# A change to a kernel

A Trainium2 kernel in raw Bass. Each change is traced through the code before it is run; then its result is given, and at the end why.

## The inputs

From the reference program:

~~~python
D_MODEL = 1024
BATCH = 1
SEQ = 512
DEPTH = 2
N_META = 16
BLOCK = 128
N_FRONT = BLOCK - N_META
ROPE_THETA = 500000.0
ROT_FRAC_DIV = 4
EPS = 1e-6
NEG_INF = -1e30
D_FF = 2816
DIFF_HEADS = 4
DIFF_HEAD_DIM = 64
DIFF_V_DIM = 2 * DIFF_HEAD_DIM
DIFF_EPS = 1e-5
MLA_HEADS = 4
MLA_NOPE = 128
MLA_ROPE = 64
MLA_V = 128
MLA_Q_RANK = 256
MLA_KV_RANK = 256
SWA_HEADS = 16
SWA_KV_HEADS = 2
SWA_GROUP = SWA_HEADS // SWA_KV_HEADS
SWA_HEAD_DIM = 64
WINDOW = 128
N_EVEN = (DEPTH + 1) // 2
N_ODD = DEPTH // 2
DIFF_QK_COLS = DIFF_HEADS * 2 * DIFF_HEAD_DIM
DIFF_V_COLS = DIFF_HEADS * DIFF_V_DIM
AB_SPLITS = (DIFF_QK_COLS,
             2 * DIFF_QK_COLS,
             2 * DIFF_QK_COLS + DIFF_V_COLS,
             2 * DIFF_QK_COLS + DIFF_V_COLS + MLA_Q_RANK,
             2 * DIFF_QK_COLS + DIFF_V_COLS + MLA_Q_RANK + MLA_KV_RANK)
AB_IN_COLS = AB_SPLITS[-1] + MLA_ROPE
AB_OUT_COLS = DIFF_V_COLS + MLA_HEADS * MLA_V
SWA_Q_COLS = SWA_HEADS * SWA_HEAD_DIM
~~~

The reference program's inputs, by name, type and shape:

~~~text
x: float32 [1, 512, 1024]
meta_tokens: float32 [16, 1024]
ffn1_norm: float32 [2, 1024]
ffn1_w_gate: float32 [2, 1024, 2816]
ffn1_w_up: float32 [2, 1024, 2816]
ffn1_w_down: float32 [2, 2816, 1024]
mix_norm: float32 [2, 1024]
ab_w_in: float32 [1, 1024, 2112]
diff_lambda_q1: float32 [1, 64]
diff_lambda_k1: float32 [1, 64]
diff_lambda_q2: float32 [1, 64]
diff_lambda_k2: float32 [1, 64]
diff_subln: float32 [1, 128]
mla_q_norm: float32 [1, 256]
mla_w_uq: float32 [1, 256, 768]
mla_kv_norm: float32 [1, 256]
mla_w_ukv: float32 [1, 256, 1024]
ab_w_out: float32 [1, 1024, 1024]
swa_w_qkv: float32 [1, 1024, 1280]
swa_b_qkv: float32 [1, 1280]
swa_sinks: float32 [1, 16]
swa_w_out: float32 [1, 1024, 1024]
swa_b_out: float32 [1, 1024]
ffn2_norm: float32 [2, 1024]
ffn2_w_gate: float32 [2, 1024, 2816]
ffn2_w_up: float32 [2, 1024, 2816]
ffn2_w_down: float32 [2, 2816, 1024]
final_norm: float32 [1024]
~~~

## The kernel

This version passes the check below. Parts that the changes do not touch are left out, as marked.

~~~python
from contextlib import ExitStack
import numpy as np
import concourse.bass as bass
from concourse import mybir
F32 = mybir.dt.float32
F32R = mybir.dt.float32r
BF16 = mybir.dt.bfloat16
ACT = mybir.ActivationFunctionType
ALU = mybir.AluOpType
AX = mybir.AxisListType
P = 128
D = 1024
KD = D // P
META = 16
SEQ = 512
T = META + SEQ
HALF_T = T // 2
F = 2816
FH = F // P // 2
EPS = 1e-6
DIFF_EPS = 1e-5
# ... lines 22 to 29 stand in the diff
C_QN, C_KVN, C_SUBLN = NORMS * KD, NORMS * KD + 2, NORMS * KD + 4
C_BQKV = C_SUBLN + 1
C_BOUT = C_BQKV + 10
N_PARAMS = C_BOUT + KD
N_ROW = 4 * 64 + SH
# ... lines 35 to 51 left out
ALL = Span(0)
OUT = Span(META)
class Tile:
    def __init__(self, kind, dst, index=0, k=KD, src="x", bias=None):
        self.kind, self.dst, self.index = kind, dst, index
        self.k, self.src, self.bias = k, src, bias
        self.jobs = []
        self.beats = None
class Item:
    def __init__(self, kind, i, hd, g, p):
        self.kind, self.i, self.hd, self.g, self.p = kind, i, hd, g, p
# ... lines 63 to 70 left out
        self.turns = [self.blocks[j:j + per] for j in range(0, len(self.blocks), per)]
# ... lines 72 to 74 left out
def ab_units():
    units = [[Tile("low_rank", "craw", i)] for i in range(4)]
# ... lines 77 to 87 left out
def swa_units():
    units = [[Tile("rope_p", "sk", bias=0)], [Tile("value", "sv", bias=1)]]
# ... lines 90 to 93 left out
def attention_items(which):
    items = []
    if which == "ab":
        for kind, g0 in (("mla", 0), ("diff", 5)):
            items += [Item(kind, i, hd, g0 + hd, i - 1) for hd in range(4) for i in range(1, 5)]
            items += [Item(kind, 0, hd, g0 + 4, hd) for hd in range(4)]
# ... lines 100 to 105 stand in the diff
    att = dict(n=0, x=0, t=0, mix=0, g=0)
    def units(kind, ks, tiles_each, **more):
        st = dict(kind=kind, u0=len(unit_k), o0=at["o"], **more)
# ... lines 109 to 114 left out
    def stats(span, sq):
        s = dict(span=span, a=at["a"], r=at["r"], sq=sq)
        at["a"] += 2
        at["r"] += 1
        return s
    def splits_h(st):
        at["norm"] += 1
# ... lines 122 to 127 stand in the diff
                  norm=at["norm"], span=span, stats=stats(span, at["sq"]) if first else None)
            st = units("dn", [FH] * KD, [1] * KD, k=FH, span=span, scale=0.5, weights="dn",
                       w0=(2 * n + half) * KD, act_lo=(2 * n + half + 1) * FH, last=False)
# ... lines 131 to 137 stand in the diff
            if t.bias is not None:
                at["bias"] += 1
                t.biased = at["bias"]
        for n, t in enumerate(flat):
# ... lines 142 to 162 left out
        items = attention_items(which)
        in_pair = [None, None]
        for m, it in enumerate(items):
            it.m, it.n = m, att["n"]
            att["n"] += 1
            pairs = (0, 1) if it.kind == "diff" else (m % 2,)
# ... lines 169 to 181 left out
            if it.kind == "mla" and m == 0:
                it.after = tiles["mv", 3], tiles["mqr", 1], tiles["mv", 3]
            elif it.kind == "diff" and it.i == 1:
                it.after = None, tiles["dk", it.hd], tiles["dv", it.hd]
            elif it.kind == "swa" and it.i == 1:
# ... lines 187 to 193 stand in the diff
        splits_h(st)
    ffn(0, ALL)
    projections("ab", ab_units())
    out_projection("abo", ALL, False)
# ... lines 198 to 202 left out
    stages.append(dict(kind="final", stats=stats(OUT, at["sq"])))
    return stages, unit_k, unit_last
def build(nc, x_t, w_gu, w_dn, w_ab, w_uq, w_ukv, w_abo, w_swa, w_swo, params, row, consts,
          tables, masks, out):
    stages, unit_k, unit_last = plan()
    ab, swa = (st for st in stages if st["kind"] == "proj")
    stats_of_ab = ab["stats"]["r"]
    ctx = ExitStack()
    with ctx:
        cursor = [(nc.sbuf_base + 31) // 32 * 32]
        def place(name, shape, dt, at=None):
# ... lines 214 to 218 left out
        ROW = T * 4
# ... lines 220 to 225 left out
        act_lo = place("act_lo", [P, FH, T], F32R)
        raw = place("raw", [P, 2, KT_MAX * P], F32)
        w_hi = place("w_hi", [P, 2, KT_MAX * P], F32R)
        w_lo = place("w_lo", [P, 2, KT_MAX * P], F32R)
# ... lines 230 to 237 left out
        rows = place("rows", [P, N_ROW], F32)
# ... lines 239 to 252 left out
        o_mse = place("o_mse", [P, 4], F32)
        o_rstd = place("o_rstd", [P, 4], F32)
        ident, rot_p, rot_m = con[:, 0:P], con[:, P:2 * P], con[:, 2 * P:3 * P]
        one_col, minus_half = con[:, 3 * P:3 * P + 1], con[:, 3 * P + 1:3 * P + 2]
# ... lines 257 to 268 left out
        att = [place(f"att{i}", [P, T], F32, at_att + i * ROW) for i in range(19)]
        mqn, mqr, mkn = att[9:13], att[13:15], att[15:19]
        kr = [(att[3], att[8])]
        dq = att[0:3] + att[15:16]
        dk = [(att[i], att[i + 1]) for i in (4, 6, 9, 11)]
        dv = place("dv", [P, 5, 512], F32, at_att + 19 * ROW)
        mv = place("mv", [P, 5, 512], F32, at_att + 19 * ROW + 10240)
        sq = place("sq", [P, 8, T], F32, at_att)
        sq = [sq[:, i, :] for i in range(8)]
        sk = [place("sk", [P, T], F32, at_att + 8 * ROW)]
        sv = place("sv", [P, 5, P], F32, at_att + 9 * ROW)
        pt_swa = place("pt_swa", [P, 2, 6 * P], F32, at_att + 9 * ROW + 5 * P * 4)
        e_win = place("e_win", [P, 2, 2, 3 * P], F32, at_att + 9 * ROW + 17 * P * 4)
        sk_win = place("sk_win", [P, 2, 4, 2 * P + META], F32, at_att + 9 * ROW + 29 * P * 4)
        dest = {"dq": dq, "dk": dk, "kr": kr, "mqn": mqn, "mqr": mqr, "mkn": mkn, "dv": dv,
# ... lines 284 to 295 left out
        o_nat = place("o_nat", [P, 512], F32, at_square_sum)
# ... lines 297 to 300 left out
        def sem(name):
            return ctx.enter_context(nc.semaphore(name))
        consts_in, tables_in, h_in = sem("consts_in"), sem("tables_in"), sem("h_in")
        landed = [sem("landed0"), sem("landed1")]
        hi_ready = sem("hi_ready")
        lo_ready = sem("lo_ready")
# ... lines 307 to 317 left out
        gated = sem("gated")
        act_hi_ready = sem("act_hi_ready")
        act_lo_ready = sem("act_lo_ready")
# ... lines 321 to 326 left out
        scores_full = sem("scores_full")
# ... lines 328 to 335 left out
        o_mean = sem("o_mean")
        o_rstd_ready = sem("o_rstd_ready")
        o_taken = sem("o_taken")
        o_ready = sem("o_ready")
        o_turned = sem("o_turned")
# ... lines 341 to 346 stand in the diff
            return 16 * (u // 2 + 1)
        block = ctx.enter_context(nc.Block())
        @block.sync
        def _(sp):
# ... lines 351 to 354 left out
            for u in range(2):
                sp.dma_start(raw[:, u, 0:KD * P], w_gu[u, :, :]).then_inc(landed[u], 16)
            sp.dma_start(con[:, :], consts).then_inc(consts_in, 16)
            sp.dma_start(mask_bf[:, :], masks).then_inc(consts_in, 16)
            sp.dma_start(rows[:, :], row.partition_broadcast(P)).then_inc(consts_in, 16)
            sp.dma_start(tab[:, :, :], tables).then_inc(tables_in, 16)
            sources = {"dn": w_dn, "abo": w_abo, "swo": w_swo}
            def load_pairs(src, w0, u0, k, first, last):
                with sp.Fori(first, last) as i:
                    for c in range(2):
                        sp.wait_ge(lo_ready, i * 2 + (u0 + c - 1))
                        sp.dma_start(raw[:, (u0 + c) % 2, 0:k * P],
                                     src[bass.ds(i * 2 + (w0 + c), 1), :, :].rearrange("a p n -> (a p) n")
                                     ).then_inc(landed[(u0 + c) % 2], 16)
            for st in stages:
# ... lines 370 to 375 left out
                elif st["kind"] == "proj":
                    u0 = st["u0"]
                    load_pairs(w_ab, 0, u0, KD, 0, 2)
                    for n, src in ((4, w_ab[4, :, :]), (5, w_uq[0, :, :]), (6, w_uq[1, :, :]),
                                   (7, w_ukv[0, :, :]), (8, w_ukv[1, :, :])):
                        sp.wait_ge(lo_ready, u0 + n - 1)
                        sp.dma_start(raw[:, (u0 + n) % 2, 0:unit_k[u0 + n] * P], src
                                     ).then_inc(landed[(u0 + n) % 2], 16)
                    load_pairs(w_ab, 5, u0 + 9, KD, 0, 6)
            for d in range(KD):
                sp.wait_ge(final_ready, d + 1)
                sp.dma_start(out[:, d, :], final[:, d, META:T]).then_inc(stored, 16)
            sp.wait_ge(stored, 16 * KD)
        @block.tensor
        def _(pe):
# ... lines 391 to 415 left out
            def gate_up(st):
                u0, o0, span, norm, s = st["u0"], st["o0"], st["span"], st["norm"], st["stats"]
                first = 0
                if s:
                    for c in range(2):
                        pe.wait_ge(lo_ready, u0 + c + 1)
                        if o0 + c >= 2:
                            pe.wait_ge(tile_out, o0 + c - 1)
                        for k in range(KD):
                            if c == 0:
                                pe.wait_ge(xg_lo_ready, KD * norm + k + 1)
# ... lines 427 to 434 left out
                with pe.Fori(first, FH) as f:
                    for c in range(2):
                        pe.wait_ge(lo_ready, f * 2 + (u0 + c + 1))
# ... lines 438 to 442 left out
            def down(st):
                u0, o0, span, nk = st["u0"], st["o0"], st["span"], st["k"]
                if st["act_lo"]:
                    pe.wait_ge(act_lo_ready, st["act_lo"] - 1)
                else:
                    pe.wait_ge(o_lo, st["o_lo"])
                with pe.Fori(0, KD // 2) as i:
                    for c in range(2):
                        pe.wait_ge(lo_ready, i * 2 + (u0 + c + 1))
                        pe.wait_ge(tile_out, i * 2 + (o0 + c - 1))
                        for k in range(nk):
                            if k == nk - 1 and c == 0 and st["act_lo"]:
                                pe.wait_ge(act_lo_ready, st["act_lo"])
# ... lines 456 to 458 left out
            def auxiliary(jobs, pair=None):
                for what, a, of in jobs:
# ... lines 461 to 464 left out
                    else:
                        if of.bias is None:
                            pe.wait_ge(tile_out, of.o + 1)
                        else:
                            pe.wait_ge(biased, of.biased)
# ... lines 470 to 482 left out
            def scores(it):
                q0 = TILE_START[it.i]
                if it.after:
                    plain, rope, value = it.after
                    if plain:
                        pe.wait_ge(tile_out, plain.o + 1)
                        pe.wait_ge(aux_out, plain.jobs[0][1] + 1)
                    pe.wait_ge(rope_done, rope.rope)
                    pe.wait_ge(aux_out, value.jobs[0][1] + 1)
                for c, (x, pair, before) in enumerate(it.sets):
# ... lines 493 to 518 left out
                    mm.then_inc(scores_full, 1)
            turn_free = []
            def turn_probabilities(it, part):
                if part == 0:
                    if it.kind == "diff":
                        pe.wait_ge(mix_ready, it.mix)
                    else:
                        pe.wait_ge(exp_done, it.sets[0][0] + 1)
                if turn_free:
                    pe.wait_ge(*turn_free.pop())
                for place_in_bank, (kv, _, col, _) in enumerate(it.turns[part]):
                    if it.kind == "swa":
                        src = e_win[:, it.m % 2, kv, col:col + P]
                    elif it.kind == "diff":
                        src = mix[:, it.m % 2, col:col + P]
                    else:
                        src = e_buf[it.m % 2][:, 0, col:col + P]
                    mm = pe.transpose(turn_ps[:, place_in_bank * P:(place_in_bank + 1) * P], src, ident)
                mm.then_inc(pt_full, 1)
                turn_free.append((pt_out, it.t0 + part + 1))
            def values(it):
                pe.wait_ge(pt_out, it.t_end)
                if it.p == 0 and it.g:
                    pe.wait_ge(o_taken, it.g)
                pt = (pt_swa if it.kind == "swa" else pt_ab)[:, it.m % 2, :]
                for kv in range(2 if it.kind == "swa" else 1):
                    blocks = [b for b in it.blocks if b[0] == kv]
                    for m, (_, pos, _, kt) in enumerate(blocks):
                        if it.kind == "swa":
                            to = value_ps[:, it.p * P + SD * kv:it.p * P + SD * (kv + 1)]
                            v = sv[:, kt, SD * kv:SD * (kv + 1)]
                        else:
                            to = value_ps[:, it.p * P:(it.p + 1) * P]
                            v = (dv if it.kind == "diff" else mv)[:, kt, it.hd * P:(it.hd + 1) * P]
                        mm = pe.matmul(to, pt[:, pos * P:(pos + 1) * P], v, start=m == 0,
                                       stop=m == len(blocks) - 1)
                mm.then_inc(pv_done, 1)
            def turn_output(it):
                if it.kind == "diff":
                    pe.wait_ge(o_ready, it.g - 4)
                else:
                    pe.wait_ge(o_taken, it.g + 1)
                pe.wait_ge(*turn_free.pop())
                for b in range(4):
# ... lines 563 to 583 stand in the diff
                    blk = 0
                    for t in its_tiles:
                        if t.beats is None:
                            pe.wait_ge(tile_out, t.o - 1)
                            pair = tiles_ps[t.o % 2]
                        else:
                            pe.wait_ge(tile_out, t.o)
                            if n and st["flat"][n - 1].beats is not None:
                                pe.wait_ge(aux_out, st["flat"][n - 1].jobs[-1][1] + 1)
# ... lines 593 to 598 left out
                        for k in range(t.k):
                            if n == 0:
                                pe.wait_ge(xg_lo_ready, KD * st["norm"] + k + 1)
# ... lines 602 to 604 left out
                            if k == (t.k - 1) // 2:
                                if n == 1:
                                    stats_spread(s["a"] + 1, ALL, s["r"])
# ... lines 608 to 630 stand in the diff
                elif st["kind"] == "dn":
                    down(st)
                elif st["kind"] == "proj":
                    projections(st)
# ... lines 635 to 639 left out
        def _(act):
            def split_hi(u, k, i=0):
# ... lines 642 to 644 left out
                act.activation(w_hi[:, u % 2, 0:k * P], raw[:, u % 2, 0:k * P], ACT.Copy
                               ).then_inc(hi_ready, 1)
            def residual_hi(norm, d, span):
                row = h[:, bass.ds(d, 1), span.first:T].rearrange("p a n -> p (a n)")
                act.activation(xg_hi[:, bass.ds(d, 1), span.first:T].rearrange("p a n -> p (a n)"), row,
                               ACT.Copy, scale=par[:, bass.ds(d + norm * KD, 1)]).then_inc(xg_hi_ready, 1)
# ... lines 651 to 661 left out
            def gate_up(st):
                u0, o0, f0 = st["u0"], st["o0"], st["f0"]
                span = st["span"]
                def feature(f, i, ks):
# ... lines 666 to 670 left out
                    act.wait_ge(gated, i + (f0 + 1))
# ... lines 672 to 677 left out
            def down(st):
                u0, o0, span = st["u0"], st["o0"], st["span"]
# ... lines 680 to 690 left out
            def exponentials(it):
                for c, (x, pair, _) in enumerate(it.sets):
# ... lines 693 to 709 left out
                    else:
                        k = 2 * it.p + c
                        e = e_buf[c if it.kind == "diff" else it.m % 2][:, 0, :]
                        if len(it.chunks) == 1:
                            dst, src = e[:, 0:it.width], slot[:, 0, 0:it.width]
                        else:
                            dst = e[:, 0:it.width].rearrange("p (c n) -> p c n", c=2)
# ... lines 717 to 723 left out
            def copy_probabilities(it, part):
                pt = (pt_swa if it.kind == "swa" else pt_ab)[:, it.m % 2, :]
                if part == 0 and it.before[2]:
                    act.wait_ge(pv_done, it.before[2].n + 1)
                act.wait_ge(pt_full, it.t0 + part + 1)
                pos, nb = it.turns[part][0][1], len(it.turns[part])
                act.activation(pt[:, pos * P:(pos + nb) * P], turn_ps[:, 0:nb * P], ACT.Copy
                               ).then_inc(pt_out, 1)
            def output_hi(it):
                act.wait_ge(o_turned, it.g + 1)
                src = turn_ps
                if it.i == 0:
                    k0 = 0 if it.kind == "diff" else 4
                    dst = act_hi[:, k0:k0 + 4, 0:META]
                    src = turn_ps.rearrange("p (f q) -> p f q", q=P)[:, :, 0:META]
                else:
                    dst = act_hi[:, it.hd + (4 if it.kind == "mla" else 0), META:T]
                if it.kind == "diff":
# ... lines 742 to 764 stand in the diff
                            act.wait_ge(tile_out, t.o + 1)
                            col = (C_QN, C_QN + 1, C_KVN, C_KVN + 1)[t.index]
                            act.activation(act_hi[:, t.index, :], craw[:, t.index, :], ACT.Copy,
                                           scale=par[:, col:col + 1]).then_inc(low_hi_ready, 1)
                            act.wait_ge(summed, t.sq - 1)
                            act.activation(square[:, :], craw[:, t.index, :], ACT.Square
                                           ).then_inc(squared, 1)
# ... lines 772 to 782 stand in the diff
                elif st["kind"] == "dn":
                    down(st)
                elif st["kind"] == "proj":
                    projections(st)
        @block.vector
        def _(dve):
            steps = [0]
            def step(ins):
                steps[0] += 1
                ins.then_inc(vec_step, 1)
                dve.wait_ge(vec_step, steps[0])
            def split_lo(u, k, i=0):
                dve.wait_ge(hi_ready, i * 2 + (u + 1))
                dve.tensor_tensor(w_lo[:, u % 2, 0:k * P], raw[:, u % 2, 0:k * P],
                                  w_hi[:, u % 2, 0:k * P], ALU.subtract).then_inc(lo_ready, 1)
            def residual_lo(norm, d, span):
                dve.wait_ge(xg_hi_ready, d + (norm * KD + 1))
                cols = slice(span.first, T)
                dve.scalar_tensor_tensor(
# ... lines 802 to 805 left out
                    op0=ALU.mult, op1=ALU.subtract).then_inc(xg_lo_ready, 1)
            def residual_square(sq0, d, span):
                row = h[:, bass.ds(d, 1), span.first:T].rearrange("p a n -> p (a n)")
                if sq0 or d:
                    dve.wait_ge(summed, d + sq0)
                dve.tensor_tensor(square[:, span.first:T], row, row, ALU.mult).then_inc(squared, 1)
# ... lines 812 to 816 left out
            def stats_take(a, span, dst):
                dve.wait_ge(aux_full, a + 1)
                dve.tensor_copy(span.sb(dst[:, :]), span.ps(aux_ps[a % 2])).then_inc(aux_out, 1)
# ... lines 820 to 843 left out
            def gate_up(st):
                u0, o0, f0, span, s = st["u0"], st["o0"], st["f0"], st["span"], st["stats"]
# ... lines 846 to 849 left out
                def feature(f, i, ks):
# ... lines 851 to 860 left out
                    dve.tensor_tensor(p_buf[:, cols], s_buf[:, cols], u_buf[:, cols], ALU.mult
                                      ).then_inc(gated, 1)
                    split_lo(u0 + 3, ks[1], i)
                    dve.wait_ge(act_hi_ready, i + (f0 + 1))
                    dve.tensor_tensor(act_lo[:, bass.ds(f, 1), cols].rearrange("p a n -> p (a n)"),
                                      p_buf[:, cols],
                                      act_hi[:, bass.ds(f, 1), cols].rearrange("p a n -> p (a n)"),
                                      ALU.subtract).then_inc(act_lo_ready, 1)
# ... lines 869 to 871 left out
            def down(st):
                u0, o0, span = st["u0"], st["o0"], st["span"]
                def pair(i, ks):
                    for c in range(2):
                        d = i * 2 + c
                        row = span.sb(h[:, bass.ds(d, 1), :].rearrange("p a n -> p (a n)"))
                        ps = span.ps(tiles_ps[(o0 + c) % 2])
                        dve.wait_ge(tile_full, i * 2 + (o0 + c + 1))
                        if st["weights"] == "dn":
                            ins = dve.scalar_tensor_tensor(out=row, in0=ps, scalar=0.5, in1=row,
                                                           op0=ALU.mult, op1=ALU.add)
                        elif st["bias"]:
                            ins = dve.scalar_tensor_tensor(out=row, in0=ps, scalar=par[:, bass.ds(d + C_BOUT, 1)],
                                                           in1=row, op0=ALU.add, op1=ALU.add)
                        else:
                            ins = dve.tensor_tensor(row, ps, row, ALU.add)
                        ins.then_inc(tile_out, 1)
                        if st["last"]:
                            dve.wait_ge(tile_out, i * 2 + (o0 + c + 1))
                            residual_square(st["sq0"], d, span)
                        if ks:
# ... lines 893 to 898 stand in the diff
            def auxiliary(jobs, pair=None):
                for what, a, of in jobs:
                    src = pair or aux_ps[a % 2]
                    if what == "columns":
                        stats_mean(a, ALL, 256)
                    elif what == "spread":
                        stats_take(a, ALL, rbc_q if of == stats_of_ab + 1 else rbc_kv)
# ... lines 906 to 917 stand in the diff
                        dve.tensor_tensor(ALL.sb(pre[:, :]), ALL.ps(src), ALL.sb(sin), ALU.mult
                                          ).then_inc(aux_out, 1)
                        dve.wait_ge(aux_out, a + 1)
                        if of.dst in ("dk", "kr"):
# ... lines 922 to 924 left out
                        elif of.dst == "sk":
                            step(dve.tensor_tensor(dst[:, :], pre[:, :], turned[:, :], ALU.add))
                            for kv in range(2):
# ... lines 928 to 930 left out
                                for i in range(1, 5):
                                    lo = 0 if i > 1 else P
                                    k0 = TILE_START[i] - P + lo
                                    cp = dve.tensor_copy(sk_win[half, kv, i - 1, lo:2 * P],
                                                         dst[half, k0:k0 + 2 * P - lo])
                            cp.then_inc(rope_done, 1)
                        else:
                            dve.tensor_tensor(dst[:, :], pre[:, :], turned[:, :], ALU.add
# ... lines 939 to 944 stand in the diff
                        dve.tensor_copy(dst[:, 1:5, cols],
                                        src[:, 0, :].rearrange("p (j n) -> p j n", j=4)
                                        ).then_inc(aux_out, 1)
            def maxima(it):
                for c, (x, pair, _) in enumerate(it.sets):
                    slot = scores_ps[pair]
                    dve.wait_ge(scores_full, x + 1)
                    if it.kind == "swa":
                        lo = 0 if it.i > 1 else P
                        k = slice(2 * it.p, 2 * it.p + 2)
                        step(dve.tensor_reduce(row_max[:, it.g % 2, k], slot[:, :, lo:2 * P + META],
                                               AX.X, ALU.max))
                        dve.scalar_tensor_tensor(out=neg_max[:, it.g % 2, k], in0=row_max[:, it.g % 2, k],
                                                 scalar=-it.scale,
                                                 in1=neg_sink[:, 2 * it.hd:2 * it.hd + 2],
                                                 op0=ALU.mult, op1=ALU.min).then_inc(max_ready, 1)
                    else:
                        k = 2 * it.p + c
                        src, axis = ((slot[:, 0, 0:it.width], AX.X) if len(it.chunks) == 1 else
                                     (slot[:, :, 0:HALF_T], AX.XY))
                        step(dve.tensor_reduce(row_max[:, it.g % 2, k:k + 1], src, axis, ALU.max))
                        dve.tensor_scalar(neg_max[:, it.g % 2, k:k + 1], row_max[:, it.g % 2, k:k + 1],
                                          -it.scale, None, ALU.mult).then_inc(max_ready, 1)
                if it.kind == "swa" and it.last:
                    dve.wait_ge(max_ready, it.sets[0][0] + 1)
                    two = rows[:, 256 + 2 * it.hd:258 + 2 * it.hd].unsqueeze(1).to_broadcast([P, 4, 2])
                    dve.tensor_tensor(sink_s[:, :].rearrange("p (i v) -> p i v", v=2),
                                      neg_max[:, it.g % 2, :].rearrange("p (i v) -> p i v", v=2),
                                      two, ALU.add).then_inc(sink_sum, 1)
            def combine(it):
                k = 2 * it.p
                dve.wait_ge(exp_done, it.sets[1][0] + 1)
                step(dve.reciprocal(coef[:, 0:1], row_sum[:, it.g % 2, k + 1:k + 2]))
                step(dve.scalar_tensor_tensor(out=coef[:, 1:2], in0=row_sum[:, it.g % 2, k:k + 1],
                                              scalar=lam[:, 5:6], in1=coef[:, 0:1],
                                              op0=ALU.mult, op1=ALU.mult))
                if it.before[2].kind == "diff":
                    dve.wait_ge(pt_full, it.before[2].t_end)
                w = it.width
                dve.scalar_tensor_tensor(out=mix[:, it.m % 2, 0:w], in0=e_buf[1][:, 0, 0:w],
                                         scalar=coef[:, 1:2], in1=e_buf[0][:, 0, 0:w],
                                         op0=ALU.mult, op1=ALU.add).then_inc(mix_ready, 1)
            def normalise(it):
                sums = row_sum[:, it.g % 2, :]
                if it.kind == "swa":
                    dve.wait_ge(sink_exp, it.hd + 1)
                    step(dve.tensor_tensor(inv_sum[:, 0, :], sums, sink_e[:, :], ALU.add))
                    step(dve.reciprocal(inv_sum[:, 1, :], inv_sum[:, 0, :]))
                    n, d = 8, SD
                else:
                    n, d = 4, P
                    dve.wait_ge(exp_done, it.sets[-1][0] + 1)
                    step(dve.reciprocal(inv_sum[:, 1, 0:4], sums[:, 0:8:2]))
                o = o_nat[:, :].rearrange("p (f d) -> p f d", d=d)
                dve.wait_ge(pv_done, it.n + 1)
                dve.tensor_tensor(o, value_ps.rearrange("p (f d) -> p f d", d=d),
                                  inv_sum[:, 1, 0:n].unsqueeze(2).to_broadcast([P, n, d]), ALU.mult
                                  ).then_inc(o_taken, 1)
                if it.kind != "diff":
                    return
                dve.wait_ge(o_taken, it.g + 1)
                step(dve.tensor_tensor(o_sq[:, :], o_nat[:, :], o_nat[:, :], ALU.mult))
                step(dve.tensor_reduce(o_ms[:, :], o_sq[:, :].rearrange("p (f d) -> p f d", d=P),
# ... lines 1008 to 1014 stand in the diff
                dve.wait_ge(o_hi, it.g + 1)
                src = turn_ps
                if it.i == 0:
                    k0 = 0 if it.kind == "diff" else 4
                    hi, lo = (x[:, k0:k0 + 4, 0:META] for x in (act_hi, act_lo))
                    src = turn_ps.rearrange("p (f q) -> p f q", q=P)[:, :, 0:META]
                else:
                    hi, lo = (x[:, it.hd + (4 if it.kind == "mla" else 0), META:T] for x in (act_hi, act_lo))
                if it.kind == "diff":
                    dve.scalar_tensor_tensor(out=lo, in0=src, scalar=gain_sub[:, 0:1], in1=hi,
# ... lines 1025 to 1055 stand in the diff
                            dst = pre
                        else:
                            dst = dest[t.dst][t.index]
# ... lines 1059 to 1063 left out
                        if t.bias is not None:
                            col = C_BQKV + t.bias
                            dve.wait_ge(tile_out, t.o + 1)
                            dve.tensor_scalar(pre[:, :], pre[:, :], par[:, col:col + 1], None, ALU.add
# ... lines 1068 to 1075 stand in the diff
                            col = (C_QN, C_QN + 1, C_KVN, C_KVN + 1)[t.index]
                            dve.wait_ge(low_hi_ready, t.low)
                            dve.scalar_tensor_tensor(out=act_lo[:, t.index, :], in0=craw[:, t.index, :],
                                                     scalar=par[:, col:col + 1], in1=act_hi[:, t.index, :],
                                                     op0=ALU.mult, op1=ALU.subtract).then_inc(low_lo_ready, 1)
# ... lines 1081 to 1094 stand in the diff
                    gate_up(st)
                elif st["kind"] == "dn":
                    down(st)
                elif st["kind"] == "proj":
                    projections(st)
                else:
# ... lines 1101 to 1103 left out
                    for d in range(KD):
                        col = (NORMS - 1) * KD + d
                        dve.scalar_tensor_tensor(out=final[:, d, META:T], in0=h[:, d, META:T],
                                                 scalar=par[:, col:col + 1], in1=rbc[:, META:T],
# ... lines 1108 to 1114 stand in the diff
                cleared[0] += 1
                pool.memset(square_sum[:, :], 0.0).then_inc(sum_clear, 1)
                pool.wait_ge(sum_clear, cleared[0])
                cols = slice(span.first, T)
                with pool.Fori(0, n) as d:
                    pool.wait_ge(squared, d + (sq0 + 1))
                    pool.tensor_tensor(square_sum[:, cols], square_sum[:, cols], square[:, cols], ALU.add
                                       ).then_inc(summed, 1)
                    pool.wait_ge(summed, d + (sq0 + 1))
            def rstd_of(a, r, n):
# ... lines 1125 to 1130 stand in the diff
            for st in stages:
                s = st.get("stats")
# ... lines 1133 to 1153 stand in the diff
    rot = np.zeros((2, P, P), f)
    for n, half, width in ((0, 8, 16), (1, 32, 64)):
        for start in (0, 64):
# ... lines 1157 to 1178 left out
def kernel(**inputs):
# ... lines 1180 to 1182 left out
    def units(w):
# ... lines 1184 to 1217 left out
    row = np.concatenate([x["diff_lambda_q1"][0], x["diff_lambda_k1"][0], x["diff_lambda_q2"][0],
# ... lines 1219 to 1237 left out
~~~

## The check

Each version is built for the chip and then run in the instruction-level simulator with its race detector on. The run must end, and the outputs must be finite and agree with the reference within bounds. A version can fail by a data race, a semaphore race, a deadlock, NaN or inf, wrong values, a read of memory that it has not written, or a refusal by the build. The simulator fills memory that was never written with NaN and refuses most reads of bytes that still belong to an earlier tile.

## Change 1, to the kernel above

~~~diff
--- before.py
+++ after.py
@@ -22,8 +22,10 @@
 LAMBDA_INIT = 0.8 - 0.6 * 1.0
 DH, DV = 4, 128
 MH = 4
+MLA_ITEMS = 5 * MH
 SH, SD = 16, 64
 KT_MAX = FH
+ZEROED = {"ab": 8, "late": 12, "swa": 16}
 TILE_START = [0] + [META + P * i for i in range(4)]
 MASKED = -1e30
 NORMS = 7
@@ -100,6 +102,25 @@
     else:
         items += [Item("swa", i, j, 10 + j, i - 1) for j in range(8) for i in range(1, 5)]
     return items
+def beats_of(items):
+    beats = [{} for _ in range(len(items) + 6)]
+    for it in items:
+        diff = it.kind == "diff"
+        turn = it.m + (2 if diff else 1)
+        steps = dict(scores=it.m, turn=turn, values=turn + 1)
+        if diff:
+            steps["combine"] = it.m + 1
+        if it.last:
+            steps["normalise"] = turn + 1
+            if diff:
+                steps["output_norm"] = turn + 2
+            steps["output"] = turn + (3 if diff else 2)
+        for step, beat in steps.items():
+            assert step not in beats[beat]
+            beats[beat][step] = it
+    while not beats[-1]:
+        beats.pop()
+    return beats
 def plan():
     unit_k, unit_last, stages = [], [], []
     at = dict(o=0, a=0, r=0, sq=KD, norm=0, rope=0, bias=0, low=0)
@@ -122,6 +143,7 @@
         st.update(last=True, norm=at["norm"], sq0=at["sq"])
         at["sq"] += KD
     def ffn(n, span):
+        at["gated"] = 2 * FH * (n + 1)
         for half in range(2):
             first = half == 0
             units("gu", [KD] * 2 * FH, [1] * 2 * FH, w0=(2 * n + half) * 2 * FH, f0=(2 * n + half) * FH,
@@ -131,7 +153,7 @@
         splits_h(st)
     def projections(which, its_units):
         st = units("proj", [sum(t.k for t in ts) for ts in its_units], [len(ts) for ts in its_units],
-                   which=which, units=its_units, norm=at["norm"], stats=stats(ALL, at["sq"]))
+                   which=which, units=its_units, norm=at["norm"], act_lo=at["gated"], stats=stats(ALL, at["sq"]))
         flat = [t for ts in its_units for t in ts]
         for n, t in enumerate(flat):
             t.o = st["o0"] + n
@@ -187,7 +209,7 @@
                 it.after = None, tiles["sq", it.hd], tiles["sv", 0]
             it.before = [items[m - k] if m >= k else None for k in range(5)]
         att["g"] = items[-1].g + 1
-        st.update(flat=flat, items=items, a_end=at["a"], groups=att["g"])
+        st.update(flat=flat, items=items, beats=beats_of(items), groups=att["g"])
     def out_projection(weights, span, bias):
         st = units("dn", [KD] * KD, [1] * KD, k=KD, span=span, scale=1.0, bias=bias,
                    weights=weights, w0=0, act_lo=None, o_lo=att["g"])
@@ -341,6 +363,7 @@
         o_hi = sem("o_hi")
         o_lo = sem("o_lo")
         final_ready = sem("final_ready")
+        zeroed = sem("zeroed")
         stored = sem("stored")
         vec_step = sem("vec_step")
         def landed_count(u):
@@ -563,21 +586,21 @@
                     mm = pe.transpose(turn_ps[:, b * P:(b + 1) * P], o_nat[:, b * P:(b + 1) * P], ident)
                 mm.then_inc(o_turned, 1)
                 turn_free.append((o_lo, it.g + 1))
-            def beat(items, m):
-                at = lambda k: items[k] if 0 <= k < len(items) else None
-                if at(m):
-                    scores(at(m))
-                if at(m - 1):
-                    turn_probabilities(at(m - 1), 0)
-                if at(m - 2):
-                    values(at(m - 2))
-                if at(m - 1) and len(at(m - 1).turns) > 1:
-                    turn_probabilities(at(m - 1), 1)
-                if at(m - 3) and at(m - 3).last:
-                    turn_output(at(m - 3))
+            def beat(steps):
+                if "output" in steps:
+                    turn_output(steps["output"])
+                if "scores" in steps:
+                    scores(steps["scores"])
+                turn = steps.get("turn")
+                if turn:
+                    turn_probabilities(turn, 0)
+                if "values" in steps:
+                    values(steps["values"])
+                if turn and len(turn.turns) > 1:
+                    turn_probabilities(turn, 1)
             def projections(st):
-                s, items = st["stats"], st["items"]
-                n, m = 0, 0
+                s, beats = st["stats"], iter(st["beats"])
+                n = 0
                 for at, its_tiles in enumerate(st["units"]):
                     u = st["u0"] + at
                     pe.wait_ge(lo_ready, u + 1)
@@ -608,23 +631,19 @@
                                 if n and st["flat"][n - 1].beats is None:
                                     auxiliary(st["flat"][n - 1].jobs)
                             if t.beats and k + 1 in t.beats[0]:
-                                beat(items, m)
-                                m += 1
+                                beat(next(beats))
                         mm.then_inc(tile_full, 1)
                         if n == 0:
                             stats_columns(s["a"], ALL, s["sq"])
                         if t.beats:
                             if t.beats[1][0]:
-                                beat(items, m)
-                                m += 1
+                                beat(next(beats))
                             auxiliary(t.jobs, tiles_ps[0])
                             if t.beats[1][1]:
-                                beat(items, m)
-                                m += 1
+                                beat(next(beats))
                         n += 1
-                while m < len(items) + 3:
-                    beat(items, m)
-                    m += 1
+                for steps in beats:
+                    beat(steps)
             for st in stages:
                 if st["kind"] == "gu":
                     gate_up(st)
@@ -742,23 +761,22 @@
                     act.activation(dst, src, ACT.Copy, scale=gain_sub[:, 0:1]).then_inc(o_hi, 1)
                 else:
                     act.activation(dst, src, ACT.Copy).then_inc(o_hi, 1)
-            def beat(items, m):
-                at = lambda k: items[k] if 0 <= k < len(items) else None
-                if at(m - 1):
-                    copy_probabilities(at(m - 1), 0)
-                if at(m):
-                    exponentials(at(m))
-                if at(m - 1) and len(at(m - 1).turns) > 1:
-                    copy_probabilities(at(m - 1), 1)
-                if at(m - 3) and at(m - 3).last:
-                    output_hi(at(m - 3))
+            def beat(steps):
+                if "output" in steps:
+                    output_hi(steps["output"])
+                turn = steps.get("turn")
+                if turn:
+                    copy_probabilities(turn, 0)
+                if "scores" in steps:
+                    exponentials(steps["scores"])
+                if turn and len(turn.turns) > 1:
+                    copy_probabilities(turn, 1)
             def projections(st):
-                items, m = st["items"], 0
+                beats = iter(st["beats"])
                 for at, its_tiles in enumerate(st["units"]):
                     u = st["u0"] + at
                     for _ in (its_tiles[0].beats or [()])[0]:
-                        beat(items, m)
-                        m += 1
+                        beat(next(beats))
                     split_hi(u + 2, unit_k[u + 2])
                     for t in its_tiles:
                         if t.kind == "low_rank":
@@ -772,11 +790,9 @@
                         if t.beats:
                             for there in t.beats[1]:
                                 if there:
-                                    beat(items, m)
-                                    m += 1
-                while m < len(items) + 3:
-                    beat(items, m)
-                    m += 1
+                                    beat(next(beats))
+                for steps in beats:
+                    beat(steps)
             for st in stages:
                 if st["kind"] == "gu":
                     gate_up(st)
@@ -893,6 +909,8 @@
                             split_lo(u0 + c + 2, ks[c], i)
                         if st["last"] and st["norm"] < NORMS - 1:
                             residual_lo(st["norm"], d, span)
+                if st["act_lo"] is None:
+                    dve.wait_ge(lo_ready, u0 + 2)
                 with dve.Fori(0, KD // 2 - 1) as i:
                     pair(i, (st["k"], st["k"]))
                 pair(KD // 2 - 1, unit_k[u0 + KD:u0 + KD + 2])
@@ -906,12 +924,9 @@
                     elif what == "rotate":
                         cos, sin = (cos_p, sin_p) if of.kind == "rope_p" else (cos_m, sin_m)
                         dst = dest[of.dst][of.index]
-                        if of.dst in ("dk", "kr"):
-                            dve.memset(dst[0][64:P, :], 0.0)
-                            dve.memset(dst[1][0:64, :], 0.0)
-                        elif of.dst == "sk":
-                            dve.memset(sk_win[64:P, 0, :, :], 0.0)
-                            dve.memset(sk_win[0:64, 1, :, :], 0.0)
+                        if of.dst in ("dk", "kr", "sk"):
+                            dve.wait_ge(zeroed, ZEROED["swa" if of.dst == "sk" else "late"
+                                                       if of.dst == "dk" and of.index > 1 else "ab"])
                         dve.wait_ge(tile_out, of.o + 1)
                         step(dve.tensor_tensor(turned[:, :], pre[:, :], cos, ALU.mult))
                         dve.wait_ge(aux_full, a + 1)
@@ -939,6 +954,7 @@
                                               ).then_inc(rope_done, 1)
                     else:
                         dst = dest[of.dst]
+                        dve.wait_ge(zeroed, ZEROED["swa" if of.dst == "sv" else "ab"])
                         cols = slice(of.index * P, (of.index + 1) * P)
                         dve.wait_ge(aux_full, a + 1)
                         dve.tensor_copy(dst[0:META, 0, cols], src[0:META, 1, 0:P])
@@ -1008,7 +1024,9 @@
                                        AX.X, ALU.add))
                 dve.tensor_scalar(o_mse[:, :], o_ms[:, :], 1.0 / DV, DIFF_EPS, ALU.mult, ALU.add
                                   ).then_inc(o_mean, 1)
+            def output_norm(it):
                 dve.wait_ge(o_rstd_ready, it.g - 4)
+                o = o_nat[:, :].rearrange("p (f d) -> p f d", d=P)
                 dve.tensor_tensor(o, o, o_rstd[:, :].unsqueeze(2).to_broadcast([P, 4, P]), ALU.mult
                                   ).then_inc(o_ready, 1)
             def output_lo(it):
@@ -1025,31 +1043,21 @@
                                              op0=ALU.mult, op1=ALU.subtract).then_inc(o_lo, 1)
                 else:
                     dve.tensor_tensor(lo, src, hi, ALU.subtract).then_inc(o_lo, 1)
-            def beat(items, m):
-                at = lambda k: items[k] if 0 <= k < len(items) else None
-                if at(m - 4) and at(m - 4).last:
-                    output_lo(at(m - 4))
-                if at(m - 1) and at(m - 1).kind == "diff":
-                    combine(at(m - 1))
-                if at(m):
-                    maxima(at(m))
-                if at(m - 3) and at(m - 3).last:
-                    normalise(at(m - 3))
+            def beat(steps):
+                for name, does in (("output", output_lo), ("combine", combine), ("output_norm", output_norm),
+                                   ("scores", maxima), ("normalise", normalise)):
+                    if name in steps:
+                        does(steps[name])
             def projections(st):
-                for v in (("dv", "mv") if st["which"] == "ab" else ("sv",)):
-                    step(dve.memset(dest[v][:, 0, :], 0.0))
-                if st["which"] == "swa":
-                    step(dve.memset(e_win[:, :, :, 2 * P + META:3 * P], 0.0))
                 turned_last = 0
-                s, items, m = st["stats"], st["items"], 0
+                s, beats = st["stats"], iter(st["beats"])
                 stats_mean(s["a"], ALL, D)
                 stats_take(s["a"] + 1, ALL, rbc)
                 for at, its_tiles in enumerate(st["units"]):
                     u = st["u0"] + at
                     for t in its_tiles:
                         for _ in (t.beats or [()])[0]:
-                            beat(items, m)
-                            m += 1
+                            beat(next(beats))
                         pair = tiles_ps[t.o % 2 if t.beats is None else 0]
                         dve.wait_ge(tile_full, t.o + 1)
                         if t.kind in ("rope_p", "rope_m", "value"):
@@ -1068,8 +1076,7 @@
                                               ).then_inc(biased, 1)
                             dve.wait_ge(biased, t.biased)
                         if t.beats and t.beats[1][0]:
-                            beat(items, m)
-                            m += 1
+                            beat(next(beats))
                         if t is its_tiles[-1] and t.beats is None:
                             split_lo(u + 2, unit_k[u + 2])
                         if t.kind == "low_rank":
@@ -1081,14 +1088,10 @@
                         auxiliary(t.jobs, None if t.beats is None else tiles_ps[0])
                         if t.kind in ("rope_p", "rope_m"):
                             turned_last = t.rope
-                        if t.beats:
-                            split_lo(u + 2, unit_k[u + 2])
-                            if t.beats[1][1]:
-                                beat(items, m)
-                                m += 1
-                while m < len(items) + 4:
-                    beat(items, m)
-                    m += 1
+                        if t.beats and t.beats[1][1]:
+                            beat(next(beats))
+                for steps in beats:
+                    beat(steps)
             dve.wait_ge(tables_in, 16)
             for st in stages:
                 if st["kind"] == "gu":
@@ -1108,7 +1111,7 @@
                                                  op0=ALU.mult, op1=ALU.mult).then_inc(final_ready, 1)
         @block.gpsimd
         def _(pool):
-            cleared = [0]
+            cleared, zero_steps = [0], [0]
             def sum_squares(sq0, n, span, taken):
                 if taken:
                     pool.wait_ge(aux_full, taken)
@@ -1125,6 +1128,49 @@
                 pool.wait_ge(aux_out, a + 1)
                 pool.tensor_tensor(rstd[:, 0:n], mean_sq[:, 0:n], minus_half.to_broadcast([P, n]), ALU.pow
                                    ).then_inc(rstd_ready, 1)
+            def zeros(*rows):
+                for row in rows:
+                    zero_steps[0] += 1
+                    pool.memset(row, 0.0).then_inc(zeroed, 1)
+                    pool.wait_ge(zeroed, zero_steps[0])
+            def halves(*pairs):
+                return [row for a, b in pairs for row in (a[64:P, :], b[0:64, :])]
+            def split_lo(u, k):
+                pool.wait_ge(lo_ready, u)
+                pool.wait_ge(hi_ready, u + 1)
+                pool.tensor_tensor(w_lo[:, u % 2, 0:k * P], raw[:, u % 2, 0:k * P],
+                                   w_hi[:, u % 2, 0:k * P], ALU.subtract).then_inc(lo_ready, 1)
+                pool.wait_ge(lo_ready, u + 1)
+            def beat(steps):
+                if "scores" in steps and steps["scores"].kind == "diff" and steps["scores"].n == MLA_ITEMS:
+                    pool.wait_ge(scores_full, steps["scores"].sets[0][0])
+                    zeros(*halves(*dk[2:4]))
+                if "output_norm" in steps:
+                    it = steps["output_norm"]
+                    pool.wait_ge(o_mean, it.g - 4)
+                    pool.tensor_tensor(o_rstd[:, :], o_mse[:, :], minus_half.to_broadcast([P, 4]), ALU.pow
+                                       ).then_inc(o_rstd_ready, 1)
+                    pool.wait_ge(o_rstd_ready, it.g - 4)
+            def projections(st, taken):
+                beats = iter(st["beats"])
+                for at, its_tiles in enumerate(st["units"]):
+                    u = st["u0"] + at
+                    for t in its_tiles:
+                        if t.kind == "low_rank" and t.index % 2 == 1:
+                            sum_squares(t.sq - 2, 2, ALL, taken)
+                            a = t.jobs[-1][1]
+                            rstd_of(a, stats_of_ab + 1 + t.index // 2, 6)
+                            taken = a + 1
+                        if t.beats:
+                            for _ in t.beats[0]:
+                                beat(next(beats))
+                            split_lo(u + 2, unit_k[u + 2])
+                            for there in t.beats[1]:
+                                if there:
+                                    beat(next(beats))
+                for steps in beats:
+                    beat(steps)
+                return taken
             pool.wait_ge(consts_in, 64)
             sum_squares(0, KD, ALL, 0)
             taken = 0
@@ -1133,21 +1179,19 @@
                 if s:
                     rstd_of(s["a"], s["r"], len(s["span"].stat_starts))
                     taken = s["a"] + 1
+                if st["kind"] == "proj":
+                    pool.wait_ge(act_lo_ready, st["act_lo"])
+                    if st["which"] == "ab":
+                        zeros(dv[:, 0, :], mv[:, 0, :], *halves(kr[0], *dk[0:2]))
+                    else:
+                        zeros(sv[:, 0, :], e_win[:, :, :, 2 * P + META:3 * P],
+                              sk_win[64:P, 0, :, :], sk_win[0:64, 1, :, :])
                 if st["kind"] == "dn" and st["last"]:
                     if not st["act_lo"]:
                         pool.wait_ge(o_lo, st["o_lo"])
                     sum_squares(st["sq0"], KD, st["span"], taken)
-                elif st["kind"] == "proj" and st["which"] == "ab":
-                    for t in st["flat"]:
-                        if t.kind == "low_rank" and t.index % 2 == 1:
-                            sum_squares(t.sq - 2, 2, ALL, taken)
-                            a = t.jobs[-1][1]
-                            rstd_of(a, stats_of_ab + 1 + t.index // 2, 6)
-                            taken = a + 1
-                    for g in range(5):
-                        pool.wait_ge(o_mean, g + 1)
-                        pool.tensor_tensor(o_rstd[:, :], o_mse[:, :], minus_half.to_broadcast([P, 4]), ALU.pow
-                                           ).then_inc(o_rstd_ready, 1)
+                elif st["kind"] == "proj":
+                    taken = projections(st, taken)
     return nc
 def shape_constants():
     f = np.float32
~~~

### Trace

1. Hunks in order.
- Constants: `MLA_ITEMS = 20`; `ZEROED` 8, 12, 16.
- `beats_of`: per-beat step table; diff items turn at m+2, others at m+1.
- `at["gated"] = 2*FH*(n+1)`; proj gets `act_lo`; `beats` replaces `a_end`.
- New semaphore `zeroed`.
- PE `beat`: output, scores, turn 0, values, turn 1 (`turn_ps`, `value_ps`, `turn_free`).
- ACT `beat`: output_hi, copy 0, exponentials, copy 1.
- DVE `down`: wait `lo_ready >= u0+2` for out projections.
- DVE memsets of dk, kr, sk_win, dv, mv, sv, e_win removed; waits on `zeroed` added.
- `output_norm` split from `normalise`; DVE `beat` reordered; DVE `split_lo` for beat tiles removed.
- Pool: `zeros`, `split_lo`, `beat`, `projections` (`w_lo`, `o_rstd`, `lo_ready`, `zeroed`).

2. Item numbers. ab: mla m=0..19 (g 0..3, then g=4 for the META items 16..19), diff m=20..39 (g 5..9). Last items: 3, 7, ..., 39. mla last item m: normalise m+2, output m+3. diff last item m: normalise m+3, output_norm m+4, output m+5. Collisions at the seam: turns 20 (item 19), 22 (item 20); values 21, 23; outputs 22, 28. No step repeats in a beat, so the assert holds. The highest index is 39+5=44, inside 46 entries. The tile-side `t.beats` counts are left out; the `next(beats)` calls are no more than before, and the list has 45 entries.

3. `zeroed` counts. ab: dv, mv, then `halves` of three pairs, 2+6=8. Late: `halves(*dk[2:4])` gives 4, total 12. swa: 4 rows, total 16. All agree with `ZEROED`. Each memset is followed by `pool.wait_ge(zeroed, zero_steps[0])`, so increments are serial. `n == MLA_ITEMS` picks item 20, kind diff. Swa items have n≥40 and kind swa. Operands are SBUF with starts 0 and 64, legal for GpSimd.

4. Early zeroing. Pool waits `act_lo_ready >= 22` for ab, which is 2·FH·1, the last increment of ffn 0. Some of the att region's aliasing lines (in 257 to 268) are left out. Before the wait, Pool runs `rstd_of(s["a"])`, which waits `aux_out`. That chain runs through `stats_columns`, `summed` and the residual squares of the last down stage, so the previous stage is finished. DVE reaches `stats_mean` without any `zeroed` wait, so there is no cycle. kr = att[3], att[8] and dk[0:2] = att[4..7] are disjoint from mqn, mqr and mkn.

5. Late zeroing: dk[2], dk[3] = att[9..12] = mqn. Pool waits `scores_full >= sets[0][0]` of item 20. Each mla item has one set, so x=20: all 20 mla score groups have completed, and matmuls complete in order. DVE wrote mqn before PE read it. DVE's rotate for dk index 2, 3 waits `zeroed >= 12`. Could that wait sit before beat 20 in DVE's program? The old memset of the same bytes stood in that rotate and needed the mla scores done. DVE's `maxima(19)` supplied that, so the rotate follows beat 19. Pool needs only scores of beat 19. Does a Pool `split_lo` stand between beat 19 and beat 20 and depend on DVE passing the rotate? It needs `hi_ready` from ACT and `lo_ready >= u`. ACT's `split_hi` of that unit precedes the tile's later beats. No cycle shows in the printed lines.

6. `lo_ready` now has two producers. Pool's `split_lo(u)` waits `lo_ready >= u` before its increment and `>= u+1` after. On the DVE side, `down` waits `lo_ready >= u0+2`, covering Pool's last split of units u0, u0+1, before DVE's split of u0+2. If a plain tile followed a beat tile inside projections, DVE's split would sit behind `tile_full`, which follows PE's `lo_ready` wait for an earlier unit only. The unit lists are left out. The old code placed beats from some tile onward. WAR on `w_lo[u%2]`: `hi_ready >= u+1` comes from ACT's `split_hi`, whose waits (642 to 644) are left out. ACT overwrites the `w_hi` slot read by the same matmuls. DVE's `split_lo` also relies on `hi_ready` alone.

7. `mix[m%2]`. `combine(m)` runs at beat m+1 and waits `pt_full >= before[2].t_end`. Turn(m-2) is on PE at beat m, needing `mix_ready` from combine(m-2) at beat m-1: no cycle. `e_buf` overwrite: exponentials(m+1) at beat m+1 against combine(m) reading both buffers. The ACT waits (693 to 709) are left out. DVE's order puts combine before maxima in both versions, and `max_ready` of m+1 follows combine(m). At the seam, exponentials(20) writes e_buf[1], which turn(19) reads. ACT's `copy_probabilities(19, 0)` waits `pt_full` first. Part 1 exists only with more than `per` blocks; item 19 has i=0.

8. `pt[m%2]`. copy(m) at beat m+2 waits `pv_done` of m-2, whose values run at beat m+1. Closed.

9. `value_ps`. For last item m=23: values at 26, normalise at 26; values(24) at 27 waits `o_taken >= g`. DVE's normalise at beat 26 needs `pv_done` from PE beat 26. PE beat 26 needs `mix_ready` for turn(24), from combine at beat 25. This is acyclic. Seam: values(19) and normalise at 21, values(20) at 23.

10. `row_sum`/`neg_max` by g%2. Normalise(g) reads `row_sum[g%2]` at beat m+3. Group g+2 first writes at beat m+5, behind `max_ready` from a later DVE instruction. The reciprocal is `step`ped, so it has completed.

11. `o_nat` and `turn_ps`. diff: normalise at 26, Pool pow and `output_norm` at 27, `turn_output` at 28, next normalise at 30. `output_lo` at 28 waits `o_hi`, which waits `o_turned`, so PE's read precedes DVE's next write. `output_norm` is ordered after normalise's writes through `o_mean` → `o_rstd_ready`. `turn_output` pops `turn_free`: each turn pops and appends, so one entry is present, including at beats 22 and 44. After `turn_output`, the turn in the same beat waits `o_lo`; DVE runs `output_lo` first in that beat, and ACT runs `output_hi` first. PE's scores before it need `before` waits (left out). ACT and DVE read `turn_ps` serially through `o_hi`. `o_rstd` rewrite: the pow for g+1 waits `o_mean`, issued after the `step`s that follow output_norm(g) on DVE. This chain existed before.

12. Pool blocking on `o_mean` in beat 27 delays later `split_lo`. DVE's normalise at 26 precedes it in the same beat order, and PE's beat 26 precedes any unit needing that split, since the split serves u+2. The new `taken` return raises an `aux_full` wait to a value already reached. swa zeroing follows the same stats chain as step 4.

13. No certain fault appeared. The riskiest new access is Pool's late zeroing of att[9..12], closed by `pool.wait_ge(scores_full, steps["scores"].sets[0][0])` and DVE's `zeroed >= 12`. Possible remaining faults: a semaphore race on the shared `lo_ready` or a race on exponent buffers, both resting on unprinted lines. The forecast is a pass.

Verdict before the run: it passes the check (chance of passing: 62 in 100).

### Result

The version passed the check.

## Why change 1 passed

A near version failed with a data race:

~~~text
RaceCondition: Serialization hazard (Pool instruction with Q7 core 4 writing SBUF partitions 64-79 then Pool instruction with Q7 core 0 writing SBUF partitions 64-79): the earlier instruction is Pool instruction #34 and engine Pool is only synchronized with Pool instructions through #31 when the current instruction issues; two Q7 cores both reading, or both writing, the same 16 SBUF partitions at the same time can corrupt data and hang the Pool engine (seen on trn2 hardware). Make the Pool engine wait for the earlier instruction's completion before it issues the current one.
Earlier instruction:
I-10578 :  PL Memset out=[dt.float32@mv_107_set:[[2560, 128], [1, 512]]] mode=Const constant=0 
[cut]
~~~

From that version to this one (the hunks that bear on the fault; 4 others are left out):

~~~diff
--- before.py
+++ after.py
@@ -26,4 +26,5 @@
 SH, SD = 16, 64
 KT_MAX = FH
+ZEROED = {"ab": 8, "late": 12, "swa": 16}
 TILE_START = [0] + [META + P * i for i in range(4)]
 MASKED = -1e30
@@ -1111,5 +1112,5 @@
         @block.gpsimd
         def _(pool):
-            cleared = [0]
+            cleared, zero_steps = [0], [0]
             def sum_squares(sq0, n, span, taken):
                 if taken:
@@ -1130,6 +1131,7 @@
             def zeros(*rows):
                 for row in rows:
-                    z = pool.memset(row, 0.0)
-                z.then_inc(zeroed, 1)
+                    zero_steps[0] += 1
+                    pool.memset(row, 0.0).then_inc(zeroed, 1)
+                    pool.wait_ge(zeroed, zero_steps[0])
             def halves(*pairs):
                 return [row for a, b in pairs for row in (a[64:P, :], b[0:64, :])]
~~~

The weak place is Pool's `zeros`, which mixes memsets starting at partition 0 with memsets starting at 64. The rule is stated in the message: two Q7 cores writing the same 16 partitions at once is a hazard. The message names partitions, not bytes. The Trainium skill, GPSIMD Engine Reference, adds that consecutive Pool instructions are no barrier between cores.

The near version issued the memsets back to back, with one `z.then_inc(zeroed, 1)` after the loop. The earlier instruction, I-10578, writes `mv` as `[[2560, 128], [1, 512]]`. That is `mv[:, 0, :]`, which starts at 0, so core 4 holds partitions 64-79. The later instruction is cut from the message. It is likely the next row, `a[64:P, :]` of `kr[0]`, because cores count from the operand's start partition and core 0 then holds 64-79.

In this version every memset increments `zeroed` and is followed by `pool.wait_ge(zeroed, zero_steps[0])`, so each one completes before the next issues. The counts become 2+6=8, 8+4=12 and 12+4=16, matching `ZEROED`. Before the change these memsets ran on DVE, where no Q7 cores are involved. The hazard is real on trn2; this version was not run on a chip.

The trace in hindsight. Step 3 quoted the deciding wait, but only for serial increments. It called starts 0 and 64 legal and never tested the overlap of Q7 cores. Step 13 ranked the late zeroing of att[9..12] riskiest, while the near run failed in the early ab `zeros`.

Step 12 is false in "The new `taken` return raises an `aux_full` wait": the removed loop already set `taken = a + 1`, so the value is unchanged.

Steps 2, 4, 5, 6, 7 and 11 rested on left-out lines: beat counts, aliasing, `sets`, unit lists, ACT waits and `before` waits. The pass settles the `lo_ready` and exponent-buffer doubts in the simulator only.

To carry over. When partial-partition memsets move to GpSimd, list each operand's start partition.
